# A change to a kernel

A Trainium2 kernel in Tile for eight cores. Each change is traced through the code before it is run; then its result is given, and at the end why.

## The inputs

From the reference program:

~~~python
D_MODEL = 1024
BATCH = 1
SEQ = 2048
DEPTH = 1
GRID_W = 64
CTX_LEN = 256
HEAD_DIM = 64
ATT_W = D_MODEL // 2
NA_HEADS = ATT_W // HEAD_DIM
NA_ROWS_MAX = 8
NA_COLS = 16
NA_QCOLS = 16
SG_W = D_MODEL // 4
SG_GROUPS = 4
SG_CHUNK = 128
CV_W = D_MODEL // 4
CV_GROUPS = 4
CV_KERNEL = 31
MIX_W = ATT_W + SG_W + CV_W
N_IN = 3 * ATT_W + 2 * SG_W + 2 * CV_W
D_FF = 256 * ((8 * D_MODEL // 3 + 255) // 256)
FFN_KERNEL = 3
EPS = 1e-6
NEG_INF = -1e30
kernel_name = "hybrid_natten_gmlp_conformer_dit"
_drawn_inputs = setup_float32
def setup_float32(seed: int = 0) -> dict:
    key = jax.random.key(0)
    ks = jax.random.split(key, 24)
    D = D_MODEL
    def n(k, shape, s):
        return jax.random.normal(k, shape, jnp.float32) * s
    return {
        "x": n(ks[0], (BATCH, SEQ, D), 1.0),
        "c": n(ks[1], (BATCH, D), 1.0),
        "ctx": n(ks[2], (BATCH, CTX_LEN, D), 1.0),
        "c_ctx": n(ks[3], (D,), 1.0),
        "ada_w": n(ks[4], (DEPTH, D, 6 * D), 0.5 * D ** -0.5),
        "ada_b": n(ks[5], (DEPTH, 6 * D), 0.02),
        "norm1_g": 1.0 + n(ks[6], (DEPTH, D), 0.05),
        "w_in": n(ks[7], (DEPTH, D, N_IN), D ** -0.5),
        "na_rpb": n(ks[8], (DEPTH, NA_HEADS, 2 * NA_ROWS_MAX - 1, 2 * NA_COLS - 1), 0.5),
        "sg_norm_g": 1.0 + n(ks[9], (DEPTH, SG_W), 0.05),
        "sg_norm_b": n(ks[10], (DEPTH, SG_W), 0.02),
        "sg_w": n(ks[11], (DEPTH, SG_GROUPS, SG_CHUNK, SG_CHUNK), SG_CHUNK ** -0.5),
        "sg_b": 1.0 + n(ks[12], (DEPTH, SG_GROUPS, SG_CHUNK), 0.1),
        "cv_w": n(ks[13], (DEPTH, CV_KERNEL, CV_W), CV_KERNEL ** -0.5),
        "cv_b": n(ks[14], (DEPTH, CV_W), 0.02),
        "cv_norm_g": 1.0 + n(ks[15], (DEPTH, CV_W), 0.05),
        "cv_norm_b": n(ks[16], (DEPTH, CV_W), 0.02),
        "w_out": n(ks[17], (DEPTH, MIX_W, D), MIX_W ** -0.5),
        "norm2_g": 1.0 + n(ks[18], (DEPTH, D), 0.05),
        "ffn_w_up": n(ks[19], (DEPTH, D, 2 * D_FF), D ** -0.5),
        "ffn_conv_w": n(ks[20], (DEPTH, FFN_KERNEL, D_FF), FFN_KERNEL ** -0.5),
        "ffn_conv_b": n(ks[21], (DEPTH, D_FF), 0.02),
        "ffn_w_down": n(ks[22], (DEPTH, D_FF, D), D_FF ** -0.5),
        "final_norm_g": 1.0 + n(ks[23], (D,), 0.05),
    }
def setup_float32(seed=0):
    import zlib
    import numpy as np
    out = dict(_drawn_inputs(seed))
    spreads = {}
    factors = {'ctx': 3.263,
     'norm1_g': 4.757,
     'na_rpb': 7.868,
     'sg_norm_g': 8.0,
     'sg_norm_b': 22.964,
     'sg_b': 5.053,
     'cv_b': 48.034,
     'cv_norm_g': 51.378,
     'cv_norm_b': 174.631,
     'norm2_g': 3.609,
     'ffn_conv_b': 26.999}
    for name, (base, spread) in spreads.items():
        noise = np.random.default_rng([zlib.crc32(name.encode()), seed]).standard_normal(out[name].shape)
        drawn = base * np.exp(spread * noise) if base else spread * noise
        out[name] = __import__('jax').numpy.asarray(drawn.astype(out[name].dtype))
    for name, factor in factors.items():
        out[name] = (out[name] * factor).astype(out[name].dtype)
    return out
def setup_inputs():
    return {k: jnp.asarray(v).astype(jnp.bfloat16) for k, v in setup_float32(0).items()}
~~~

## The kernel

This version passes the check below. Parts that the changes do not touch are left out, as marked.

~~~python
import contextlib
import numpy as np
import ml_dtypes
import concourse.bass as bass
import concourse.tile as tile
from concourse import mybir
from concourse.libnrt import (
    PhysicalAddress,
    get_dma_mask_from_physical,
    logical_to_physical_core_id,
)
F32 = mybir.dt.float32
BF = mybir.dt.bfloat16
ACT = mybir.ActivationFunctionType
ALU = mybir.AluOpType
AX = mybir.AxisListType
ALL = ("core_a", "core_b", "hbm")
NC8 = [list(range(8))]
HS = 664
def input_shard_spec():
    return {
        "ctx": (None, ALL, None),
    }
def _mask_table():
    m = np.zeros((8, 4, 32, 2, 12, 40), np.float32)
    for core in range(8):
        for rq in range(4):
            sr = min(max(4 * core + rq - 4, 0), 24)
            for half in range(2):
                for cq in range(32):
                    sc = min(max(half * 32 + cq - 8, 0), 48)
                    kr = 4 * core - 4 + np.arange(12)[:, None]
                    kc = 24 * half + np.arange(40)[None, :]
                    ok = (kr >= sr) & (kr < sr + 8) & (kc >= sc) & (kc < sc + 16)
                    m[core, rq, cq, half] = np.where(ok, 0.0, 1e30)
    return m.reshape(8, 128, 960).astype(ml_dtypes.bfloat16)
def _edge_table():
    e = np.ones((8, 128, 2), np.float32)
    e[0, :, 0] = 0.0
    e[7, :, 1] = 0.0
    return e
def _peer(arm, r):
    base = arm.logical - arm.logical % 8
    ph = logical_to_physical_core_id(base + r, arm.node_id_4, trn_type="TRN2")
    return PhysicalAddress.from_phys(ph, node_id=arm.node_id_4), get_dma_mask_from_physical(
        arm.pa.phys, ph
    )
def _pick(mask, n):
    es = [e for e in range(16) if mask >> e & 1][:n]
    assert len(es) == n, (hex(mask), n)
    return sum(1 << e for e in es)
def _two_masks(m1, m2):
    if bin(m1).count("1") <= bin(m2).count("1"):
        a = _pick(m1, 8)
        b = _pick(m2 & ~a, 8)
    else:
        b = _pick(m2, 8)
        a = _pick(m1 & ~b, 8)
    return a, b
LAT = {("pe", "dve"): 0.2, ("pe", "act"): 0.2, ("dve", "dve"): 0.12, ("act", "act"): 0.1}
class Sched:
    def __init__(self):
        self.t = {}
    def add(self, name, eng, dur, deps, prio, emit, alloc=None, until=(), ready=0.0):
        self.t[name] = (eng, dur, deps, prio, emit, alloc, until, ready)
    def order(self, prio=lambda n, p: p, caps=(("pT", 2), ("a", 1))):
        caps = dict(caps)
        end, free = {}, {}
        hist = {tag: [] for tag in caps}
        left, seq = dict(self.t), []
        ndep = {n: len(v[2]) for n, v in left.items()}
        users = {}
        for n, v in left.items():
            for d in v[2]:
                users.setdefault(d, []).append(n)
        avail = {n for n in left if not ndep[n]}
        base = {n: left[n][7] for n in avail}
        while left:
            best = {}
            for n in avail:
                eng, dur, deps, p, emit, alloc, until, ready = left[n]
                e = max(base[n], free.get(eng, 0.0))
                if alloc:
                    h = hist[alloc]
                    if len(h) >= caps[alloc]:
                        old = h[len(h) - caps[alloc]]
                        if any(u not in end for u in old):
                            continue
                        e = max(e, max(end[u] for u in old) + 0.1)
                best.setdefault(eng, []).append((e, -prio(n, p), n))
            assert best, ("stuck", sorted(left))
            pick = None
            for eng, c in best.items():
                m = min(x[0] for x in c)
                x = min((x for x in c if x[0] <= m + 0.02), key=lambda x: x[1:])
                if pick is None or x[0] < pick[0]:
                    pick = x
            e, _, n = pick
            eng, dur, deps, p, emit, alloc, until, ready = left.pop(n)
            avail.remove(n)
            end[n] = free[eng] = e + dur
            if alloc:
                hist[alloc].append(until)
            seq.append((e, n))
            for u in users.get(n, ()):
                ndep[u] -= 1
                if not ndep[u]:
                    avail.add(u)
                    ue = left[u][0]
                    base[u] = max(
                        [left[u][7]]
                        + [end[d] + (LAT.get((self.t[d][0], ue), 0.1)) for d in left[u][2]]
                    )
        return seq, end
    def run(self):
        for _, n in self.order()[0]:
            self.t[n][4]()
BIAS1, VL, ADA2, WG = 3.0, 3.0, 0.0, 0.0
ACT_CP = (1, 4, 7, 10, 13)
def kernel(tc, ins, outs):
    nc = tc.nc
    sp, act, dve, pool, pe = nc.sync, nc.scalar, nc.vector, nc.gpsimd, nc.tensor
    out = outs[0]
    x2d = ins["x"][0]
    ENG = mybir.EngineType
    mask_d = nc.inline_tensor(_mask_table(), name="mask_tab")
    edge_d = nc.inline_tensor(_edge_table(), name="edge_tab")
    ident_d = nc.inline_tensor(np.eye(128).astype(ml_dtypes.bfloat16), name="ident_tab")
    tab_d = nc.dram_tensor("rpb_tab", [32 * (8 * HS + 1)], BF)
    vd = nc.dram_tensor("v_rows", [768, 520], BF)
    outbuf = nc.dram_tensor("outbuf", [8, 256, 1024], BF)
    es = contextlib.ExitStack()
    with es:
        es.enter_context(tc.manual_schedule(engines={ENG.Pool, ENG.SP}))
        cp = es.enter_context(tc.sbuf_pool(name="const", bufs=1))
        AR = es.enter_context(tc.sbuf_pool(name="arena", bufs=1))
        tp = es.enter_context(tc.sbuf_pool(name="tmp", bufs=2))
        class Region:
            def __init__(self, base, size):
                self.cur, self.end = base, base + size
            def tile(self, shape, dt=BF, name="t"):
                n = int(np.prod(shape[1:])) * mybir.dt.size(dt)
                n = (n + 31) // 32 * 32
                off = self.cur
                self.cur += n
                assert self.cur <= self.end, (name, self.cur, self.end)
                return AR.tile(shape, dt, name=name, offset=off)
        def tmp(n=256, dt=F32):
            return tp.tile([128, 288], F32, tag="f", name="ftmp", bufs=6)[:, 0:n]
        K = 1024
        w_in = Region(0, 40 * K).tile([128, 8, 2560], BF, name="w_in")
        w_out = Region(40 * K, 16 * K).tile([128, 8, 1024], BF, name="w_out")
        diag = Region(64 * K, 16 * K).tile([128, 62, 128], BF, name="diag")
        ada2 = Region(80 * K, 8 * K).tile([128, 8, 512], BF, name="ada2")
        EA = Region(88 * K, 20 * K)
        A = Region(108 * K, 40 * K)
        mod_a1 = cp.tile([128, 8, 4], F32, name="mod_a1")
        mod_a2 = cp.tile([128, 8, 4], F32, name="mod_a2")
        kvc = cp.tile([128, 8, 8, 32], BF, name="kvc")
        kall = cp.tile([128, 3, 4, 256], BF, name="kall")
        eprev = cp.tile([128, 8], BF, name="eprev")
        enext = cp.tile([128, 8], BF, name="enext")
        cc = es.enter_context(
            tc.collective(
                replica_groups=NC8,
                shared_outs=[
                    mod_a1[:], mod_a2[:], kvc[:], kall[:], vd[:, :], eprev[:], enext[:],
                    outbuf[:, :, :],
# ... lines 169 to 174 left out
        rowsc = cp.tile([16, 128], BF, name="rowsc")
        rows0 = cp.tile([64, 128], BF, name="rows0")
        ident = cp.tile([128, 128], BF, name="ident")
# ... lines 178 to 180 left out
        xs = EA.tile([128, 2, 1024], BF, name="xs")
        xh = EA.tile([64, 1024], BF, name="xh")
        ada1 = EA.tile([128, 8, 256], BF, name="ada1")
        ada_src = ins["ada_w"][0].rearrange("(k p) c -> p k c", p=128)
        def load_x(j):
            sp.dma_start(out=xs[:, j, :], in_=x2d[bass.ds(spid * 256 + 128 * j, 128), :])
        def load_ada1(k):
            sp.dma_start(out=ada1[:, k : k + 4], in_=ada_src[:, k : k + 4, bass.ds(spid * 256, 256)])
# ... lines 189 to 198 left out
        rows2 = cp.tile([62, 128], BF, name="rows2")
        sp.dma_start(out=rows2[:], in_=ins["cv_w"][0].rearrange("k (a b) -> (k a) b", b=128))
        tb = A.tile([8, HS], BF, name="tb")
# ... lines 202 to 206 left out
        def load_win(lo):
            for k in range(8):
                sp.dma_start(out=w_in[:, k, lo : lo + 512], in_=win_src[:, k, lo : lo + 512])
        load_win(512)
        dve.tensor_scalar(out=tb[:], in0=tb[:], scalar1=-1.0, scalar2=None, op0=ALU.mult)
        sp.dma_start(
            out=bass.AP(tab_d, 0, [[HS, 8], [8 * HS + 1, 32], [1, HS]]),
# ... lines 214 to 216 left out
        mask = A.tile([128, 2, 480], BF, name="mask")
# ... lines 218 to 221 left out
        biash = [A.tile([128, 8, 736], BF, name=f"bias{i}") for i in range(2)]
        def load_bias(half):
            for rq in range(4):
                off = 32 + (3 - rq) * 40 + (7 if half else 15)
                sp.dma_start(
                    out=biash[half][
                        rq * 32 : rq * 32 + 32, :, half * 256 : half * 256 + 480
                    ],
                    in_=bass.AP(tab_d, off, [[8 * HS, 32], [HS, 8], [1, 480]]),
                )
# ... lines 232 to 234 left out
        rows1 = cp.tile([102, 128], BF, name="rows1")
# ... lines 236 to 243 left out
        sgw = A.tile([128, 4, 128], BF, name="sgw")
        sp.dma_start(out=sgw[:], in_=ins["sg_w"][0].rearrange("g p q -> p g q"))
        sng = A.tile([128, 256], BF, name="sng")
        snb = A.tile([128, 256], BF, name="snb")
        sp.dma_start(out=sng[:], in_=ins["sg_norm_g"][0:1, :].partition_broadcast(128))
        sp.dma_start(out=snb[:], in_=ins["sg_norm_b"][0:1, :].partition_broadcast(128))
        edge = cp.tile([128, 2], F32, name="edge")
        sp.dma_start(out=edge[:], in_=edge_d[bass.ds(spid, 1), :, :].rearrange("o p c -> (o p) c"))
        eps = cp.tile([128, 1], F32, name="eps")
        dve.memset(eps[:], 1e-6)
        junk = cp.tile([128, 1], F32, name="junk")
        act.activation(junk[:], eps[:], ACT.Tanh)
        ones = cp.tile([128, 128], BF, name="ones")
        dve.memset(ones[:], 1.0)
        bd = cp.tile([128, 128], BF, name="bd")
# ... lines 259 to 261 left out
        cen = cp.tile([128, 128], BF, name="cen")
        dve.tensor_tensor(out=cen[:], in0=ident[:], in1=bd[:], op=ALU.subtract)
        nhalf = cp.tile([128, 1], F32, name="nhalf")
        dve.memset(nhalf[:], -0.5)
        onesf = cp.tile([128, 128], F32, name="onesf")
        dve.memset(onesf[:], 1.0)
        bd2 = cp.tile([128, 2], BF, name="bd2")
# ... lines 269 to 271 left out
        ss = cp.tile([128, 3], F32, name="ss")
# ... lines 273 to 275 left out
        def mm_tile(shape, dt=F32, name="mm"):
            return ps.tile(shape, dt, tag="a", name=name, bufs=8)
        colsc = cp.tile([128, 16], F32, name="colsc")
# ... lines 279 to 281 left out
        th = cp.tile([128, 16], F32, name="th")
# ... lines 283 to 286 left out
        cs = cp.tile([128, 8, 2], BF, name="cs")
        dve.tensor_scalar(
            out=cs[:].rearrange("p k s -> p s k"),
            in0=th[:].rearrange("p (s k) -> p s k", s=2),
            scalar1=0.5, scalar2=None, op0=ALU.mult,
        )
        pm = mm_tile([128, 4])
# ... lines 294 to 299 left out
        mm1 = cp.tile([128, 4], F32, name="mm1")
        dve.tensor_copy(out=mm1[:], in_=pm[:])
        identf = cp.tile([128, 128], F32, name="identf")
        dve.tensor_copy(out=identf[:], in_=ident[:])
        xsq = EA.tile([128, 1024], BF, name="xsq")
        xsq2 = EA.tile([128, 1024], BF, name="xsq2")
# ... lines 306 to 314 left out
        rs1 = cp.tile([128, 3], F32, name="rs1")
        qz = cp.tile([128, 8, 256], BF, name="qz")
# ... lines 317 to 324 left out
        xT = cp.tile([128, 8, 320], BF, name="xT")
# ... lines 326 to 339 left out
        for j in range(3):
            n = 128 if j < 2 else 64
            dg = tmp(128)
            dve.tensor_scalar(
                out=dg, in0=identf[:], scalar1=rs1[:, j : j + 1], scalar2=None, op0=ALU.mult
            )
            pe.matmul(
                prs[:, j * 128 : j * 128 + n], lhsT=onesf[:], rhs=dg[:, 0:n], start=True, stop=True
            )
        RSb = EA.tile([128, 320], BF, name="RSb")
        act.copy(RSb[:], prs[:])
        xnT = EA.tile([128, 8, 320], BF, name="xnT")
# ... lines 352 to 356 left out
        cols0 = cp.tile([128, 64], F32, name="cols0")
# ... lines 358 to 360 left out
        cols2 = cp.tile([128, 62], F32, name="cols2")
        p2 = mm_tile([128, 62], BF)
        pe.transpose(p2[:], rows2[:], ident[0:62, 0:62])
        dve.tensor_scalar(out=cols2[:], in0=p2[:], scalar1=0.5, scalar2=None, op0=ALU.mult)
        mod1 = cp.tile([128, 16, 2], F32, name="mod1")
        dve.tensor_tensor(
# ... lines 367 to 369 left out
        A1 = cp.tile([128, 8, 2], F32, name="A1")
# ... lines 371 to 375 left out
        hT = A.tile([128, 8, 320], BF, name="hT")
# ... lines 377 to 391 left out
        def winmm(p, col, lo, hi):
            for k in range(8):
                pe.matmul(
                    p, lhsT=w_in[:, k, col : col + 128], rhs=hT[:, k, lo:hi],
                    start=(k == 0), stop=(k == 7),
                )
        kvc_m = A.tile([128, 8, 32], BF, name="kvc_m")
# ... lines 399 to 406 left out
        vown = cp.tile([128, 2, 520], BF, name="vown")
# ... lines 408 to 426 left out
        for i in range(62):
            dve.tensor_scalar(
                out=diag[:, i, :], in0=cen[:], scalar1=cols2[:, i : i + 1], scalar2=None,
                op0=ALU.mult,
            )
        def neighbours(sem, to_prev, to_next):
            for arm in tc.SwitchCoreId([ENG.Pool], n=256):
# ... lines 434 to 438 left out
                for m, pa_, lst in ((a, pp, to_prev), (b, pn, to_next)):
                    for src, dst in lst:
                        sub = _pick(m, 8 // len(lst))
                        m &= ~sub
                        trs.append(
                            bass.RemoteDMATransfer(
                                dma_engine_mask=sub, srcs=[src],
# ... lines 446 to 449 left out
        def vdv(i):
            return vd[256 * i : 256 * i + 256, :].rearrange("(j p) f -> p j f", p=128)
        EB = Region(88 * K, 20 * K)
        PTs = [EB.tile([128, 6, 128], BF, name=f"PT{i}") for i in range(3)]
        Pb = [EB.tile([128, 744], BF, name=f"P{i}") for i in range(3)]
        vL = [EB.tile([128, 4, 520], BF, name=f"vL{i}") for i in range(2)]
# ... lines 456 to 470 left out
        def load_v(half):
            for g in range(4):
                sp.dma_start(
                    out=vL[half][0:120, g, :],
                    in_=bass.AP(
                        vd, (192 * g + 24 * half) * 520, [[64 * 520, 3], [520, 40], [1, 520]]
                    ),
                )
        load_v(0)
        load_v(1)
        sgb = A.tile([128, 2, 128], BF, name="sgb")
# ... lines 482 to 492 left out
        def load_up(i):
            w = Region(up_off[i] * K, 8 * K).tile([128, 2, 8, 256], BF, name=f"w_up{i}")
            for s in (1, 0):
                for k in range(0, 8, 2):
                    sp.dma_start(
                        out=w[:, s, k : k + 2],
                        in_=up_src[:, k : k + 2, s * 2816 + i * 256 : s * 2816 + i * 256 + 256],
                    )
            w_up[i] = w
# ... lines 502 to 506 left out
        for t in range(4):
# ... lines 508 to 512 left out
            dve.tensor_scalar(
                out=qv[64:128, 2 * t + 1], in0=pq[64:128], scalar1=-0.125, scalar2=None,
                op0=ALU.mult,
            )
        vc = cp.tile([128, 2, 520], BF, name="vc")
        dve.memset(vc[:], 1.0)
        kc_v = kvc[:].rearrange("p t r c -> p t (r c)")
        uT = A.tile([128, 2, 256], BF, name="uT")
# ... lines 521 to 524 left out
        vn = A.tile([128, 2, 256], BF, name="vn")
        for j in range(2):
# ... lines 527 to 534 left out
            st = tp.tile([128, 6], F32, name="st", bufs=2)
            dve.bn_stats(st[:], gv)
            ag = tp.tile([128, 2], F32, name="ag", bufs=2)
            dve.bn_aggr(ag[:], st[:])
            dve.tensor_scalar(
                out=ag[:, 1:2], in0=ag[:, 1:2], scalar1=1e-6, scalar2=None, op0=ALU.add
            )
            rv = tp.tile([128, 1], F32, name="rv", bufs=2)
            pool.tensor_tensor(out=rv[:], in0=ag[:, 1:2], in1=nhalf[:], op=ALU.pow)
            gb = tp.tile([128, 256], BF, name="gb", bufs=2)
# ... lines 545 to 550 left out
        for half in range(2):
# ... lines 552 to 558 left out
        cols1 = cp.tile([128, 102], F32, name="cols1")
# ... lines 560 to 562 left out
        cvb = cp.tile([128, 2], BF, name="cvb")
        dve.tensor_copy(out=cvb[:], in_=cols1[:, 0:2])
        cvc = cp.tile([128, 2], F32, name="cvc")
        wsT = A.tile([128, 4, 128], BF, name="wsT")
# ... lines 567 to 570 left out
        hc = A.tile([128, 2, 288], BF, name="hc")
# ... lines 572 to 576 left out
        mixT = cp.tile([128, 8, 256], BF, name="mixT")
        yc = EB.tile([128, 2, 256], F32, name="yc")
        ycb = Region(108 * K, K).tile([128, 2, 256], BF, name="ycb")
        rsx = A.tile([128, 2, 4, 64], BF, name="rsx")
        vr = cp.tile([128, 2, 4], F32, name="vr")
        mod2 = cp.tile([128, 32], F32, name="mod2")
        A2 = cp.tile([128, 8], F32, name="A2")
        mm2 = cp.tile([128, 4], F32, name="mm2")
        x1T = Region(148 * K, 8 * K).tile([128, 8, 256], F32, name="x1T")
        sq2 = Region(156 * K, 4 * K).tile([128, 8, 256], BF, name="sq2")
        h2 = Region(160 * K, 5 * K).tile([128, 8, 258], BF, name="h2")
        esrc = cp.tile([128, 2, 8], BF, name="esrc")
        cvh = cp.tile([128, 4], F32, name="cvh")
        dve.tensor_scalar(out=cvh[:], in0=cols1[:, 2:6], scalar1=0.5, scalar2=None, op0=ALU.mult)
        ob_ = {}
        NU = 8
        def rt(shape, dt=F32, name="rt"):
            return ps2.tile(shape, dt, tag="pT", name=name, bufs=2)
        def at(shape, dt=F32, name="at"):
            return ps2.tile(shape, dt, tag="a", name=name, bufs=1)
        def hv(ap, half):
            return ap.rearrange("p (r a c) -> p a r c", a=2, c=32)[:, half]
        def hc_(ap):
            return ap.rearrange("p (r c) -> p r c", c=32)
        L = Sched()
        add = L.add
        def S_(n):
# ... lines 604 to 606 left out
            S = psS.tile([128, 1024], F32, tag="S", name="S", bufs=2)
# ... lines 608 to 616 left out
        def TTR_(n):
            half, h = n // 8, n % 8
            s0_ = 256 if half else 32
            S = ob_["S", n]
            mn = tp.tile([128, 1], F32, name="mn", bufs=4)
            dve.tensor_tensor_reduce(
                out=S[:, s0_ : s0_ + 736], in0=S[:, s0_ : s0_ + 736],
                in1=biash[half][:, h, :], scale=1.0,
                scalar=3e38, op0=ALU.add, op1=ALU.min, accum_out=mn[:],
            )
            ob_["mn", n] = mn
        def EXP_(n):
            s0_ = 256 if n // 8 else 32
            act.activation(
                Pb[n % 3][:, 0:736], ob_.pop(("S", n))[:, s0_ : s0_ + 736], ACT.Exp,
                bias=ob_.pop(("mn", n))[:], scale=-1.0,
            )
        def T_(n):
            P = Pb[n % 3]
            l0, x0 = (256, 0) if n // 8 else (0, 480)
            pT = rt([128, 6, 128], BF, name="pT")
            for i in range(6):
                o = l0 + 120 * i if i < 4 else x0 + 128 * (i - 4)
                pe.transpose(pT[:, i, :], P[:, o : o + 128], ident[:])
            ob_["pT", n] = pT
        def CP_(n, on_act):
            pT = ob_.pop(("pT", n))
            if on_act:
                act.copy(PTs[n % 3][:], pT[:])
            else:
                dve.tensor_copy(out=PTs[n % 3][:], in_=pT[:])
        def PV_(n):
            half, h = n // 8, n % 8
            if h % 4 == 0:
                ob_["oq"] = ps2.tile([128, 4, 65], F32, tag="oq", name="oq", bufs=1)
            oq, PT = ob_["oq"], PTs[n % 3]
            for i in range(6):
                kk = 120 if i < 4 else 128
                vt = vL[half][0:120, i] if i < 4 else vc[:, i - 4]
                pe.matmul(
                    oq[:, h % 4, :], lhsT=PT[0:kk, i, :], rhs=vt[:, h * 65 : h * 65 + 65],
                    start=(i == 0), stop=(i == 5),
                )
        def ATT_(q):
            oq = ob_["oq"]
            att = tp.tile([128, 4, 64], BF, name="att", bufs=2)
            rc = tp.tile([128, 4], F32, name="rc", bufs=2)
            dve.reciprocal(rc[:], oq[:, :, 64])
            dve.tensor_tensor(
                out=att[:], in0=oq[:, :, 0:64], in1=rc[:].unsqueeze(2).broadcast_to([128, 4, 64]),
                op=ALU.mult,
            )
            ob_["att", q] = att
        def PA_(q):
            att = ob_.pop(("att", q))
            pA = rt([128, 2, 128], BF, name="pA")
            for i in range(2):
                pe.transpose(
                    pA[:, i, :], att[:, 2 * i : 2 * i + 2, :].rearrange("p h e -> p (h e)"), ident[:]
                )
            ob_["pA", q] = pA
        def MIX_(q):
            half, t0_ = q // 2, q % 2 * 2
            act.copy(
                mixT[:, t0_ : t0_ + 2, :].rearrange("p t (r c) -> p t r c", c=64)[
                    :, :, :, half * 32 : half * 32 + 32
                ],
                ob_.pop(("pA", q))[:].rearrange("p t (r c) -> p t r c", c=32),
            )
        for h in range(8):
            add(
                f"bias{h}", "pool", 1.04, [], 90 - h,
                lambda h=h: pool.tensor_tensor(
                    out=biash[1][:, h, 256:736], in0=biash[1][:, h, 256:736], in1=mask[:, 1],
                    op=ALU.add,
                ),
                ready=BIAS1,
            )
        for n in range(16):
            add(f"S{n}", "pe", 0.33, [f"E{n-2}"] if n > 1 else [], 100 - n * 0.1, lambda n=n: S_(n))
            add(
                f"R{n}", "dve", 0.85, [f"S{n}"] + ([f"bias{n-8}"] if n > 7 else []), 80 - n * 0.1,
                lambda n=n: TTR_(n),
            )
            add(
                f"E{n}", "act", 0.76, [f"R{n}"] + ([f"T{n-3}"] if n > 2 else []), 85 - n * 0.1,
                lambda n=n: EXP_(n),
            )
            add(
                f"T{n}", "pe", 0.36, [f"E{n}"], 90 - n * 0.1, lambda n=n: T_(n), alloc="pT",
                until=[f"C{n}"],
            )
            on_act = n in ACT_CP
            add(
                f"C{n}", "act" if on_act else "dve", 0.69 if on_act else 0.46,
                [f"T{n}"] + ([f"V{n-3}"] if n > 2 else []), 88 - n * 0.1,
                lambda n=n, a=on_act: CP_(n, a),
            )
            q = n // 4
            add(
                f"V{n}", "pe", 0.19, [f"C{n}"] + ([f"ATT{q-1}"] if n % 4 == 0 and q else []),
                86 - n * 0.1, lambda n=n: PV_(n), ready=VL if n < 8 else VL + 2,
            )
            if n % 4 == 3:
                add(f"ATT{q}", "dve", 0.56, [f"V{n}"], 95, lambda q=q: ATT_(q))
                add(f"PA{q}", "pe", 0.14, [f"ATT{q}"], 95, lambda q=q: PA_(q), alloc="pT", until=[f"MIX{q}"])
                add(f"MIX{q}", "act", 0.27, [f"PA{q}"], 90, lambda q=q: MIX_(q))
        def MM2_(i):
            if i == 0:
                ob_["pm2"] = rt([128, 4], name="pm2")
            for k in range(8):
                pe.matmul(
                    ob_["pm2"][:, i : i + 1], lhsT=ada2[:, k, i * 128 : (i + 1) * 128],
                    rhs=cs[:, k, 0:1], start=(k == 0), stop=(k == 7),
                )
        def MS2_():
            dve.tensor_copy(out=mm2[:], in_=ob_.pop("pm2")[:])
        def MB2_():
            ob_["inc"] = cc.remote_dma_broadcast_einops(
                mod_a2[:], mm2[:], remote_sem=s_m2, repeat="R p c -> S p R c"
            )
        def MF2_():
            dve.tensor_tensor(
                out=mod2[:], in0=mod_a2[:].rearrange("p r c -> p (r c)"), in1=cols0[:, 16:48],
                op=ALU.add,
            )
            dve.scalar_tensor_tensor(
                out=A2[:], in0=mod2[:, 16:24], scalar=1.0, in1=cols0[:, 56:64], op0=ALU.add,
                op1=ALU.mult,
            )
        for i in range(4):
            add(
                f"MM{i}", "pe", 0.21, [f"MM{i-1}"] if i else [], 55, lambda i=i: MM2_(i),
                alloc="pT" if i == 0 else None, until=["MS"], ready=ADA2,
            )
        add("MS", "dve", 0.08, ["MM3"], 70, MS2_)
        add("MB", "pool", 0.3, ["MS"], 95, MB2_)
        add(
            "MW", "pool", 0.1, ["MB", "bias7"], 50,
            lambda: cc.wait_inc(s_m2, ob_["inc"], acquire=[mod_a2[:]]),
        )
        add("MF", "dve", 0.22, ["MW"], 40, MF2_)
        cen_mm = {}
        def G_(t, i):
            if i == 0:
                ob_["pg", t] = at([128, 288], name="pg")
            for k in range(4 * i, 4 * i + 4):
                pe.matmul(
                    ob_["pg", t][:], lhsT=w_in[:, k, 2304 + t * 128 : 2432 + t * 128],
                    rhs=hT[:, k, 0:288], start=(k == 0), stop=(k == 7),
                )
        def GT_(t):
            sg_ = tmp(288)
            act.activation(sg_, ob_.pop(("pg", t))[:], ACT.Tanh, scale=0.5)
            ob_["sg", t] = sg_
        def AA_(t, i):
            if i == 0:
                ob_["pa", t] = at([128, 288], name="pa")
            for k in range(4 * i, 4 * i + 4):
                pe.matmul(
                    ob_["pa", t][:], lhsT=w_in[:, k, 2048 + t * 128 : 2176 + t * 128],
                    rhs=hT[:, k, 0:288], start=(k == 0), stop=(k == 7),
                )
        def HC_(t):
            sg_, pa = ob_.pop(("sg", t)), ob_.pop(("pa", t))
            for lo, hi, o in ((0, 256, 16), (256, 272, 0), (272, 288, 272)):
                dve.scalar_tensor_tensor(
                    out=hc[:, t, o : o + hi - lo], in0=sg_[:, lo:hi], scalar=1.0, in1=pa[:, lo:hi],
                    op0=ALU.add, op1=ALU.mult,
                )
            for o, e in ((0, 0), (272, 1)):
                dve.tensor_scalar(
                    out=hc[:, t, o : o + 16], in0=hc[:, t, o : o + 16], scalar1=edge[:, e : e + 1],
                    scalar2=None, op0=ALU.mult,
                )
        def CV_(t, i0, i1):
            if i0 == 0:
                ob_["cv", t] = at([128, 256], name="cv")
            for i in range(i0, i1):
                pe.matmul(
                    ob_["cv", t][:], lhsT=diag[:, 2 * i + t, :], rhs=hc[:, t, 1 + i : 257 + i],
                    start=(i == 0), stop=(i == 30),
                )
        def CC_():
            ob_["cc"] = rt([128, 2], name="cc")
            pe.matmul(ob_["cc"][:], lhsT=cen[:], rhs=cvb[:], start=True, stop=True)
        def CCE_():
            dve.tensor_copy(out=cvc[:], in_=ob_.pop("cc")[:])
        def YS_(t):
            act.activation(ycb[:, t, :], ob_["cv", t][:], ACT.Square, bias=cvc[:, t : t + 1])
        def YC_(t):
            act.activation(yc[:, t, :], ob_.pop(("cv", t))[:], ACT.Identity, bias=cvc[:, t : t + 1])
        def G2_(t):
            p = ob_["g2", t] = rt([128, 2, 2], name="g2")
            for j in range(2):
                pe.matmul(
                    p[:, j, :], lhsT=ycb[:, t, j * 128 : j * 128 + 128], rhs=bd2[:], start=True,
                    stop=True,
                )
        def G2E_(t):
            dve.tensor_scalar(
                out=vr[:, t, :], in0=ob_.pop(("g2", t))[:].rearrange("p a b -> p (a b)"),
                scalar1=1e-6, scalar2=None, op0=ALU.add,
            )
        def G2P_(t):
            pool.tensor_tensor(
                out=vr[:, t, :], in0=vr[:, t, :], in1=nhalf[:].broadcast_to([128, 4]), op=ALU.pow
            )
            pool.tensor_copy(
                out=rsx[:, t], in_=vr[:, t, :].unsqueeze(2).broadcast_to([128, 4, 64])
            )
        def G3_(t):
            p = ob_["g3", t] = rt([128, 2, 128], name="g3")
            rv_ = rsx[:, t].rearrange("p (a g) e -> p a (g e)", g=2)
            for a in range(2):
                pe.matmul(p[:, a, :], lhsT=rv_[:, a, :], rhs=ident[:], start=True, stop=True)
        def G3E_(t):
            dve.tensor_tensor(
                out=yc[:, t, :], in0=yc[:, t, :],
                in1=ob_.pop(("g3", t))[:].rearrange("p a c -> p (a c)"), op=ALU.mult,
            )
        def G3P_(t):
            pool.tensor_scalar(
                out=yc[:, t, :], in0=yc[:, t, :], scalar1=cvh[:, t : 1 + t],
                scalar2=cvh[:, 2 + t : 3 + t], op0=ALU.mult, op1=ALU.add,
            )
        def G3T_(t):
            act.activation(ycb[:, t, :], yc[:, t, :], ACT.Tanh)
        def G3F_(t):
            dve.scalar_tensor_tensor(
                out=mixT[:, 6 + t, :], in0=ycb[:, t, :], scalar=1.0, in1=yc[:, t, :], op0=ALU.add,
                op1=ALU.mult,
            )
        for t in range(2):
            for i in range(2):
                pre = [f"G{t}_0"] if i else ([f"cv0_{NCV-1}"] if False else [])
                add(
                    f"G{t}_{i}", "pe", 0.6, pre, 60 - t, lambda t=t, i=i: G_(t, i),
                    alloc="a" if i == 0 else None, until=[f"GT{t}"], ready=WG,
                )
                add(
                    f"A{t}_{i}", "pe", 0.6, [f"A{t}_0"] if i else [f"G{t}_1"], 59.5 - t,
                    lambda t=t, i=i: AA_(t, i), alloc="a" if i == 0 else None, until=[f"HC{t}"],
                )
            add(f"GT{t}", "act", 0.3, [f"G{t}_1"], 87, lambda t=t: GT_(t))
            add(f"HC{t}", "dve", 0.85, [f"A{t}_1", f"GT{t}"], 82, lambda t=t: HC_(t))
            cuts = list(range(0, 31, 2)) + [31]
            nc_ = len(cuts) - 1
            for i in range(nc_):
                pre = [f"cv{t}_{i-1}"] if i else [f"HC{t}"]
                add(
                    f"cv{t}_{i}", "pe", 0.132 * (cuts[i + 1] - cuts[i]), pre, 40 - t,
                    lambda t=t, a=cuts[i], b=cuts[i + 1]: CV_(t, a, b),
                    alloc="a" if i == 0 else None, until=[f"YC{t}"],
                )
            add(f"YS{t}", "act", 0.36, [f"cv{t}_{nc_-1}", "CCE"], 86, lambda t=t: YS_(t))
            add(f"YC{t}", "act", 0.36, [f"YS{t}"], 86, lambda t=t: YC_(t))
            add(f"G2_{t}", "pe", 0.05, [f"YS{t}"], 89, lambda t=t: G2_(t), alloc="pT", until=[f"G2E{t}"])
            add(f"G2E{t}", "dve", 0.08, [f"G2_{t}"], 85, lambda t=t: G2E_(t))
            add(f"G2P{t}", "pool", 1.45, [f"G2E{t}"], 95, lambda t=t: G2P_(t))
            add(f"G3_{t}", "pe", 0.15, [f"G2P{t}"], 89, lambda t=t: G3_(t), alloc="pT", until=[f"G3E{t}"])
            add(f"G3E{t}", "dve", 0.35, [f"G3_{t}", f"YC{t}"], 84, lambda t=t: G3E_(t))
            add(f"G3P{t}", "pool", 0.55, [f"G3E{t}"], 95, lambda t=t: G3P_(t))
            add(f"G3T{t}", "act", 0.32, [f"G3P{t}"], 84, lambda t=t: G3T_(t))
            add(f"G3F{t}", "dve", 0.35, [f"G3T{t}"], 81, lambda t=t: G3F_(t))
        add("CC", "pe", 0.03, [], 50, CC_, alloc="pT", until=["CCE"])
        add("CCE", "dve", 0.08, ["CC"], 60, CCE_)
        def SG_(t):
            p = ob_["sgp", t] = rt([128, 2, 128], name="sgp")
            for j in range(2):
                for g in range(2):
                    pe.matmul(
                        p[g * 64 : g * 64 + 64, j, :],
                        lhsT=vn[:, j, (2 * t + g) * 64 : (2 * t + g) * 64 + 64],
                        rhs=wsT[:, 2 * t + g, :], start=True, stop=True,
                    )
        def SE_(t):
            mx = ob_["mx", t] = tmp()
            dve.tensor_tensor(
                out=mx.rearrange("p (a b) -> p a b", a=2), in0=ob_.pop(("sgp", t))[:],
                in1=sgb[:, t, :].unsqueeze(1).broadcast_to([128, 2, 128]), op=ALU.add,
            )
        def SP_(t):
            pool.tensor_tensor(
                out=mixT[:, 4 + t, :], in0=ob_.pop(("mx", t)), in1=uT[:, t, :], op=ALU.mult
            )
        for t in range(2):
            add(
                f"SG{t}", "pe", 0.25, [], 35 - t, lambda t=t: SG_(t), alloc="pT", until=[f"SE{t}"],
                ready=10,
            )
            add(f"SE{t}", "dve", 0.35, [f"SG{t}"], 70, lambda t=t: SE_(t))
            add(f"SP{t}", "pool", 0.63, [f"SE{t}"], 40, lambda t=t: SP_(t))
        def W_(half, t):
            p = ob_["W", half, t] = rt([128, 128], name="W")
            for n, k in enumerate((4, 5, 6, 7, 0, 1, 2, 3)):
                pe.matmul(
                    p[:], lhsT=w_out[:, k, t * 128 : t * 128 + 128], rhs=hv(mixT[:, k, :], half),
                    start=(n == 0), stop=(n == 7),
                )
        def X_(half, t):
            dve.scalar_tensor_tensor(
                out=hv(x1T[:, t, :], half), in0=hc_(ob_.pop(("W", half, t))[:]),
                scalar=mod2[:, t : t + 1], in1=hv(xT[:, t, 0:256], half), op0=ALU.mult, op1=ALU.add,
            )
        def Q_(half, t):
            act.activation(
                hc_(sq2[:, t, half * 128 : half * 128 + 128]), hv(x1T[:, t, :], half), ACT.Square
            )
        def N_(half):
            p = ob_["N", half] = at([128, 1], name="N2")
            for t in range(8):
                pe.matmul(
                    p[:], lhsT=sq2[:, t, half * 128 : half * 128 + 128], rhs=ones[:, 0:1],
                    start=(t == 0), stop=(t == 7),
                )
        def NV_(half):
            v2 = ob_["v2", half] = tp.tile([128, 1], F32, name="v2", bufs=2)
            dve.tensor_scalar(
                out=v2[:], in0=ob_.pop(("N", half))[:], scalar1=1.0 / 1024, scalar2=1e-6,
                op0=ALU.mult, op1=ALU.add,
            )
        def NP_(half):
            v2 = ob_["v2", half]
            pool.tensor_tensor(out=v2[:], in0=v2[:], in1=nhalf[:], op=ALU.pow)
        def ND_(half):
            dg = ob_["dg", half] = tmp(128)
            dve.tensor_scalar(
                out=dg, in0=identf[:], scalar1=ob_["v2", half][:], scalar2=None, op0=ALU.mult
            )
        def NR_(half):
            rs2 = ob_["rs2", half] = at([128, 128], name="R2")
            pe.matmul(rs2[:], lhsT=onesf[:], rhs=ob_["dg", half], start=True, stop=True)
        def HT_(half, t):
            ht = ob_["ht", half, t] = tmp(128)
            dve.scalar_tensor_tensor(
                out=hc_(ht), in0=hv(x1T[:, t, :], half), scalar=A2[:, t : t + 1],
                in1=hc_(ob_["rs2", half][:]), op0=ALU.mult, op1=ALU.mult,
            )
        def H2_(half, t):
            act.activation(
                hv(h2[:, t, 1:257], half), hc_(ob_.pop(("ht", half, t))), ACT.Identity,
                bias=mod2[:, 8 + t : 9 + t],
            )
        def ES_(half):
            dve.tensor_copy(out=esrc[:, half, :], in_=h2[:, :, 256 if half else 1])
        def u_tile(shape, name):
            return ob_["psU"].tile(shape, F32, tag="U", name=name, bufs=4)
        def U_(half, f):
            if (half, f) == (0, 0):
                pSx.close()
                ob_["psU"] = es.enter_context(tc.psum_pool(name="psU", bufs=4, reuse_waits="tile"))
            if half == 0 and f % 2 == 0:
                ob_["U", f // 2] = u_tile([128, 2, 256], "Ub")
            for k in range(8):
                pe.matmul(
                    hv(ob_["U", f // 2][:, f % 2, :], half),
                    lhsT=w_up[f // 2][:, 1, k, (f % 2) * 128 : (f % 2) * 128 + 128],
                    rhs=hv(h2[:, k, 1:257], half), start=(k == 0), stop=(k == 7),
                )
        for half in range(2):
            mixd = [f"MIX{2*half}", f"MIX{2*half+1}", "SP0", "SP1", "G3F0", "G3F1"]
            for t in range(8):
                add(
                    f"W{half}{t}", "pe", 0.48, mixd, 34 - 10 * half - t * 0.1,
                    lambda half=half, t=t: W_(half, t), alloc="pT", until=[f"X{half}{t}"],
                )
                add(
                    f"X{half}{t}", "dve", 0.27, [f"W{half}{t}", "MF"], 76, lambda half=half, t=t: X_(half, t)
                )
                add(f"Q{half}{t}", "act", 0.2, [f"X{half}{t}"], 70, lambda half=half, t=t: Q_(half, t))
            add(
                f"N{half}", "pe", 0.18, [f"Q{half}{t}" for t in range(8)], 83,
                lambda half=half: N_(half), alloc="a", until=[f"NV{half}"],
            )
            add(f"NV{half}", "dve", 0.08, [f"N{half}"], 83, lambda half=half: NV_(half))
            add(f"NP{half}", "pool", 0.52, [f"NV{half}"], 95, lambda half=half: NP_(half))
            add(f"ND{half}", "dve", 0.2, [f"NP{half}"], 83, lambda half=half: ND_(half))
            add(
                f"NR{half}", "pe", 0.26, [f"ND{half}"], 88, lambda half=half: NR_(half), alloc="a",
                until=[f"HT{half}7"],
            )
            for t in range(8):
                add(f"HT{half}{t}", "dve", 0.27, [f"NR{half}"] + ([f"HT{half}{t-1}"] if t else []), 77, lambda half=half, t=t: HT_(half, t))
                add(f"H{half}{t}", "act", 0.3, [f"HT{half}{t}"] + (["SILU"] if half else []), 71, lambda half=half, t=t: H2_(half, t))
            add(f"ES{half}", "dve", 0.08, [f"H{half}{t}" for t in range(8)], 90, lambda half=half: ES_(half))
            for f in range(NU):
                pre = [f"H{half}{t}" for t in range(8)] + [f"E15"]
                if half or f:
                    pre.append(f"U{half}{f-1}" if f else f"U0{NU-1}")
                add(f"U{half}{f}", "pe", 0.46, pre, 15 - 5 * half - f * 0.1, lambda half=half, f=f: U_(half, f))
        add(
            "SILU", "act", 1.4, ["E15", "G3T0", "G3T1"] + [f"H0{t}" for t in range(8)], 60,
            lambda: act.activation(junk[:], eps[:], ACT.Silu),
        )
        dn_src = ins["ffn_w_down"][0].rearrange("(f p) c -> p f c", p=128)
        w_dn = {}
        def load_dn(i, reg):
            w = reg.tile([128, 2, 1024], BF, name=f"w_dn{i}")
            for f in range(2):
                sp.dma_start(out=w[:, f, :], in_=dn_src[:, 2 * i + f, :])
            w_dn[i] = w
        mtx = tc.manual_schedule(engines={ENG.PE, ENG.DVE, ENG.Activation, ENG.Pool, ENG.SP})
        mtx.__enter__()
        add("LU", "sp", 0.1, ["A1_1"], 10, lambda: [load_up(i) for i in range(1, 6)])
        add("LV", "sp", 0.1, ["LU", "cv1_15"], 10, lambda: [load_up(i) for i in range(6, 9)])
        L.run()
        for i in range(9, 11):
            load_up(i)
        Breg = Region(88 * K, 60 * K)
        hff = Breg.tile([128, 22, 256], BF, name="hff")
        for i in range(11):
            load_dn(i, Breg)
        neighbours(s_e, [(esrc[:, 0, :], enext[:])], [(esrc[:, 1, :], eprev[:])])
        cc.wait_inc(s_e, 16, acquire=[eprev[:], enext[:]])
        Ub = [ob_["U", i] for i in range(4)]
        gtags = [("pT", 2), ("pT", 2), ("oq", 1), ("a", 1)]
        Gs = {}
        def gate(f, lo, hi):
            w, cw = w_up[f // 2], (f % 2) * 128
            if f not in Gs:
                tg, nb = gtags[f % 4]
                Gs[f] = ps2.tile([128, 258], F32, tag=tg, name="G", bufs=nb)
            G = Gs[f]
            o, r = (G[:, lo:hi], h2[:, :, lo:hi]) if lo < hi else (
                G[:, 0:258:257], h2[:, :, 0:258:257]
            )
            for k in range(8):
                pe.matmul(
                    o, lhsT=w[:, 0, k, cw : cw + 128], rhs=r[:, k, :], start=(k == 0), stop=(k == 7)
                )
        tq = {}
        def ffn_a(f):
            G = Gs.pop(f)
# ... lines 1051 to 1062 left out
        def ffn_b(f):
            s0 = tmp()
            act.activation(s0, tq.pop(f), ACT.Silu)
            dve.tensor_tensor(out=hff[:, f, :], in0=Uf[f], in1=s0, op=ALU.mult)
        Uf = {f: Ub[f // 2][:, f % 2, :] for f in range(NU)}
        gate(0, 1, 257)
        gate(1, 1, 257)
        dve.tensor_scalar(
            out=h2[:, :, 0], in0=eprev[:], scalar1=edge[:, 0:1], scalar2=None, op0=ALU.mult
        )
        dve.tensor_scalar(
            out=h2[:, :, 257], in0=enext[:], scalar1=edge[:, 1:2], scalar2=None, op0=ALU.mult
        )
        gate(0, 0, 0)
        gate(1, 0, 0)
        LAG = 10
# ... lines 1079 to 1100 left out
        obs = [
            Region(156 * K, 2 * K).tile([128, 1024], BF, name="ob0"),
            Region(158 * K, 2 * K).tile([128, 1024], BF, name="ob1"),
            Region(4 * K, 2 * K).tile([128, 1024], BF, name="ob2"),
# ... lines 1105 to 1108 left out
        def down(q, t, lo, hi):
            o, n = parts[q]
            if lo == 0:
                Ds[q, t] = u_tile([128, 128], "D")[:, 0:n]
            for f in range(lo, hi):
                pe.matmul(
                    Ds[q, t], lhsT=w_dn[f // 2][:, f % 2, t * 128 : t * 128 + 128],
                    rhs=hff[:, f, o : o + n], start=(f == 0), stop=(f == 21),
                )
        def post_a(q, t):
# ... lines 1119 to 1126 left out
            sqo = reg.tile([128, 128], BF, name="sqo")
            xg = reg.tile([128, 128], BF, name="xg")
            act.activation(sqo[:, 0:n], x2, ACT.Square)
            dve.tensor_scalar(
                out=xg[:, 0:n], in0=x2, scalar1=cols1[:, 94 + t : 95 + t], scalar2=None,
                op0=ALU.mult,
            )
            Ds[q, t] = (sqo, xg)
        def post_b(q, t):
            o, n = parts[q]
            if t == 0:
                if q % 2 == 0:
                    Q[q] = [ps2.tile([128, 512], BF, tag="pT", name="pt", bufs=2) for _ in range(2)]
                else:
                    pt = ps2.tile([128, 1024], BF, tag="a", name="pt", bufs=1)
                    Q[q] = [pt[:, 0:512], pt[:, 512:1024]]
                Q[q].append(ps2.tile([128, 1], F32, tag="oq", name="pss", bufs=1))
            sqo, xg = Ds.pop((q, t))
            pt = Q[q][t // 4]
            pss = Q[q][2]
# ... lines 1147 to 1152 left out
        def finish(q):
            o, n = parts[q]
            pt0, pt1, pss = Q.pop(q)
            ob = obs[q]
            rso = tp.tile([128, 1], F32, name="rso", bufs=2)
            act.activation(rso[0:n], pss[0:n], ACT.Sqrt, bias=eps[0:n], scale=1.0 / 1024)
            dve.reciprocal(rso[0:n], rso[0:n])
            dve.tensor_scalar(
                out=ob[0:n, 0:512], in0=pt0[0:n, :], scalar1=rso[0:n], scalar2=None, op0=ALU.mult
            )
            act.activation(ob[0:n, 512:1024], pt1[0:n, :], ACT.Copy, scale=rso[0:n])
# ... lines 1164 to 1195 left out
        for q in range(3):
            for t in range(3 if q == 0 else 0, 8):
                down(q, t, 0, 22)
                post_a(q, t)
                todo.append((q, t))
                while len(todo) > 2:
                    post_b(*todo.pop(0))
        for it in todo:
            post_b(*it)
        mtx.__exit__(None, None, None)
~~~

## The check

Each version is built for the chip and then run in the instruction-level simulator with its race detector on. The run must end, and the outputs must be finite and agree with the reference within bounds. A version can fail by a data race, a semaphore race, a deadlock, NaN or inf, wrong values, a read of memory that it has not written, or a refusal by the build. The simulator fills memory that was never written with NaN and refuses most reads of bytes that still belong to an earlier tile. Tile gives a tile its slot at its first write; tiles of one tag take their slots in the order in which the code first writes them, while other ready work may be reordered; a deadlock over slots is found when the kernel is built.

## Change 1, to the kernel above

~~~diff
--- before.py
+++ after.py
@@ -57,66 +57,39 @@
         b = _pick(m2, 8)
         a = _pick(m1 & ~b, 8)
     return a, b
-LAT = {("pe", "dve"): 0.2, ("pe", "act"): 0.2, ("dve", "dve"): 0.12, ("act", "act"): 0.1}
 class Sched:
     def __init__(self):
         self.t = {}
-    def add(self, name, eng, dur, deps, prio, emit, alloc=None, until=(), ready=0.0):
-        self.t[name] = (eng, dur, deps, prio, emit, alloc, until, ready)
-    def order(self, prio=lambda n, p: p, caps=(("pT", 2), ("a", 1))):
-        caps = dict(caps)
-        end, free = {}, {}
-        hist = {tag: [] for tag in caps}
-        left, seq = dict(self.t), []
-        ndep = {n: len(v[2]) for n, v in left.items()}
-        users = {}
-        for n, v in left.items():
-            for d in v[2]:
-                users.setdefault(d, []).append(n)
-        avail = {n for n in left if not ndep[n]}
-        base = {n: left[n][7] for n in avail}
-        while left:
-            best = {}
-            for n in avail:
-                eng, dur, deps, p, emit, alloc, until, ready = left[n]
-                e = max(base[n], free.get(eng, 0.0))
-                if alloc:
-                    h = hist[alloc]
-                    if len(h) >= caps[alloc]:
-                        old = h[len(h) - caps[alloc]]
-                        if any(u not in end for u in old):
-                            continue
-                        e = max(e, max(end[u] for u in old) + 0.1)
-                best.setdefault(eng, []).append((e, -prio(n, p), n))
-            assert best, ("stuck", sorted(left))
-            pick = None
-            for eng, c in best.items():
-                m = min(x[0] for x in c)
-                x = min((x for x in c if x[0] <= m + 0.02), key=lambda x: x[1:])
-                if pick is None or x[0] < pick[0]:
-                    pick = x
-            e, _, n = pick
-            eng, dur, deps, p, emit, alloc, until, ready = left.pop(n)
-            avail.remove(n)
-            end[n] = free[eng] = e + dur
-            if alloc:
-                hist[alloc].append(until)
-            seq.append((e, n))
-            for u in users.get(n, ()):
-                ndep[u] -= 1
-                if not ndep[u]:
-                    avail.add(u)
-                    ue = left[u][0]
-                    base[u] = max(
-                        [left[u][7]]
-                        + [end[d] + (LAT.get((self.t[d][0], ue), 0.1)) for d in left[u][2]]
-                    )
-        return seq, end
+    def add(self, name, eng, dur, deps, prio, emit, **kw):
+        self.t[name] = (deps, emit)
     def run(self):
-        for _, n in self.order()[0]:
-            self.t[n][4]()
-BIAS1, VL, ADA2, WG = 3.0, 3.0, 0.0, 0.0
-ACT_CP = (1, 4, 7, 10, 13)
+        order = ORDER.split()
+        assert sorted(order) == sorted(self.t)
+        done = set()
+        for n in order:
+            deps, emit = self.t[n]
+            assert done.issuperset(deps), (n, deps)
+            emit()
+            done.add(n)
+BIAS1 = VL = ADA2 = WG = 0.0
+ACT_CP = (0, 1, 4, 6, 7, 9, 12, 15)
+ORDER = (
+    "S0 CC MM0 R0 S1 MM1 G1_0 CCE R1 E0 MM2 G1_1 E1 S2 T0 bias3 R2 GT1 MM3 S3 C0 G0_0 MS R3 "
+    "bias7 E2 T1 G0_1 C1 bias2 S4 GT0 V0 T2 R4 E3 bias6 A0_0 C2 E4 T3 A0_1 MB C3 bias5 T4 HC0 "
+    "S6 S5 bias4 V1 R6 A1_0 C4 bias0 V2 R5 A1_1 E6 V3 LU SG0 HC1 MW E5 bias1 S8 T6 SE0 cv1_0 C6 "
+    "MF S7 SP0 ATT0 cv1_1 T5 R7 cv1_2 PA0 cv1_3 MIX0 C5 V4 cv1_4 E7 R8 cv1_5 V5 cv1_6 T7 E8 "
+    "cv1_7 V6 cv1_8 C7 T8 cv1_9 C8 S10 cv1_10 R10 S9 cv1_11 SG1 R9 cv1_12 E10 V7 cv1_13 SE1 "
+    "cv1_14 E9 T10 ATT1 SP1 cv1_15 S12 LV C10 YS1 T9 R12 YC1 V8 PA1 C9 S11 cv0_0 R11 MIX1 cv0_1 "
+    "V9 E12 G2_1 cv0_2 G2E1 V10 G2P1 cv0_3 E11 S14 cv0_4 R14 T12 cv0_5 C12 S13 T11 R13 cv0_6 "
+    "E14 G3_1 cv0_7 C11 cv0_8 E13 cv0_9 G3E1 T14 G3P1 cv0_10 S15 G3T1 cv0_11 R15 T13 cv0_12 V11 "
+    "C13 cv0_13 E15 cv0_14 C14 cv0_15 ATT2 T15 YS0 G3F1 G2_0 YC0 V12 G2E0 V13 C15 G2P0 V14 V15 "
+    "PA2 ATT3 MIX2 G3_0 PA3 G3E0 MIX3 G3P0 G3T0 G3F0 W07 W02 X07 W04 Q07 X02 W00 Q02 X04 W05 "
+    "Q04 X00 W06 Q00 X05 W03 Q05 X06 W01 Q06 X03 W17 Q03 X01 W13 Q01 X17 N0 Q17 W16 X13 NV0 Q13 "
+    "NP0 W14 X16 W15 Q16 ND0 X14 NR0 Q14 X15 W11 HT00 Q15 W12 H00 HT01 X11 H01 HT02 W10 Q11 X12 "
+    "H02 HT03 Q12 X10 H03 HT04 Q10 H04 HT05 H05 HT06 H06 HT07 H07 N1 NV1 U00 SILU ES0 NP1 U01 "
+    "ND1 NR1 U02 HT10 U03 H10 HT11 H11 HT12 U04 H12 HT13 U05 H13 HT14 H14 HT15 U06 H15 HT16 U07 "
+    "H16 HT17 H17 ES1 U10 U11 U12 U13 U14 U15 U16 U17 "
+)
 def kernel(tc, ins, outs):
     nc = tc.nc
     sp, act, dve, pool, pe = nc.sync, nc.scalar, nc.vector, nc.gpsimd, nc.tensor
@@ -714,7 +687,7 @@
             )
             q = n // 4
             add(
-                f"V{n}", "pe", 0.19, [f"C{n}"] + ([f"ATT{q-1}"] if n % 4 == 0 and q else []),
+                f"V{n}", "pe", 0.19, [f"C{n}"] + ([f"V{n-1}"] if n else []) + ([f"ATT{q-1}"] if n % 4 == 0 and q else []),
                 86 - n * 0.1, lambda n=n: PV_(n), ready=VL if n < 8 else VL + 2,
             )
             if n % 4 == 3:
@@ -997,7 +970,7 @@
                 until=[f"HT{half}7"],
             )
             for t in range(8):
-                add(f"HT{half}{t}", "dve", 0.27, [f"NR{half}"] + ([f"HT{half}{t-1}"] if t else []), 77, lambda half=half, t=t: HT_(half, t))
+                add(f"HT{half}{t}", "dve", 0.27, [f"NR{half}"] + ([f"HT{half}{t-1}"] if t else []) + ([f"H{half}{t-3}"] if t > 2 else []), 77, lambda half=half, t=t: HT_(half, t))
                 add(f"H{half}{t}", "act", 0.3, [f"HT{half}{t}"] + (["SILU"] if half else []), 71, lambda half=half, t=t: H2_(half, t))
             add(f"ES{half}", "dve", 0.08, [f"H{half}{t}" for t in range(8)], 90, lambda half=half: ES_(half))
             for f in range(NU):
~~~

### Trace

1. Hunks in order.
 - `Sched` loses `LAT`, `order` and all timing. `add` keeps `(deps, emit)`, and `run` walks the literal `ORDER` with two asserts.
 - `BIAS1`, `VL`, `ADA2` and `WG` become 0.0. `ACT_CP` becomes (0,1,4,6,7,9,12,15), which moves PSUM to `PTs` copies between ScalarE and VectorE.
 - `V{n}` gains a dependency on `V{n-1}` (tag oq). `HT{half}{t}` gains one on `H{half}{t-3}` (tag f).
 - The emission order touches tags pT (2), a (1), S (2), oq (1), mn (4) and f (6), the fixed tiles `Pb`, `PTs`, `diag` and `w_in`, and semaphore `s_m2`.

2. Does the name assert hold? `cuts` is 0,2,...,30 plus 31, so `nc_` is 16 and the names are cv_0 to cv_15. `ORDER` has sixteen for each t. The W set is 07 02 04 00 05 06 03 01 and 17 13 16 14 15 11 12 10, eight per half. U00 to U07, U10 to U17, H, HT, Q and X are complete, as are bias 3,7,2,6,5,4,0,1. `**kw` swallows `alloc`, `until` and `ready`; `NCV` sits in a branch under `if False` and is never evaluated. The lists match.

3. Does `done.issuperset(deps)` hold?
 - First trips: S0, R0, S1, R1, E0, E1, S2 (needs E0), T0, R2, S3 (needs E1), C0. Each precedes its user.
 - The first swap is S6 S5. S6 needs E4 and S5 needs E3; both are emitted. R6 comes before R5. E6 needs T3 and E5 needs T2, both present.
 - C6 needs T6 and V3; C5 needs T5 and V2. V4 needs C4, V3 and ATT0, all earlier.
 - Middle: R8 needs bias0, R10 bias2, R9 bias1, R12 bias4, R11 bias3. E12 needs T9, E11 needs T8, C12 needs V9. All hold.
 - Last: E14 needs T11, C14 needs V11, E15 needs T12, C15 needs V12; then V13, V14, V15, ATT3.
 - New HT edges: HT03 follows H00, HT04 follows H01, HT13 follows H10. W07 follows SP0, SP1, G3F0, G3F1, MIX0 and MIX1.
 The second assert holds too.

4. Do the swapped heads corrupt the three-way buffers? E writes `Pb[n % 3]`: E6 overwrites `Pb[0]` after T3 read it, and E5 `Pb[2]` after T2. C6 writes `PTs[0]` after V3, C5 writes `PTs[2]` after V2. Each overwrite is emitted after the old reader, so the tracked dependency points the right way. `ob_["oq"]` is one shared name: V0 creates it, ATT0 reads it after V3, V4 replaces it after ATT0. The `V{n-1}` edge stops V5 from meeting the wrong tile, and each head's six matmuls finish their group before the next start.

5. Tag S, two slots, in write order 0,1,2,3,4,6,5,8,7,10,9,12,11,14,13,15. S6 takes S3's slot (E3 emitted), S5 takes S4's (E4), S8 takes S6's (E6), S7 takes S5's (E5), S15 takes S14's (E14). `mn` follows R order with few live against 4 slots. `pSx.close()` runs in U00, after E15.

6. Tag pT, two slots. Could a third tile come before the last PE write of an older one? The delicate case is `pm2`, written by MM0 to MM3.
 - CC, MM0, then T0 takes CC's slot after CCE. T1 takes pm2's slot; MM3 and MS are already emitted.
 - SG0 follows C3, T6 follows C4, T5 follows SE0, PA0 follows C6.
 - T7 follows C5, T8 MIX0, SG1 C7, T10 C8, T9 SE1, PA1 C10, G2_1 C9.
 - T12 follows MIX1, T11 G2E1, G3_1 C12, T14 C11, T13 G3E1, T15 C14, G2_0 C13.
 - PA2 follows C15, G3_0 G2E0, PA3 MIX2, W07 G3E0, W02 MIX3; then each W follows the X two back, ending with W10 after X11.
 Nothing circular appears.

7. Tag a, one slot: G1, GT1, G0, GT0, A0, HC0, A1, HC1, cv1, YC1, cv0, YC0, N0, NV0, NR0, HT07, N1, NV1, NR1. Every successor comes after the reader. Tag f: GT1, GT0, SE0, SE1, ND0, HT00, then HT01 reuses a slot whose tile was consumed long before.

8. Pool: MB follows MS, and MW follows MB with every core sending before it waits. `acquire=[mod_a2[:]]` covers MF's read. bias1 sits behind MW, yet no core's MB depends on bias1, so no cross-core cycle arises.

9. ScalarE copies for n = 0, 6, 9, 12, 15: it may read PSUM, bf16 at element alignment, as the Trainium skill's PSUM page states, and it writes SBUF. Legal.

10. LU follows A1_1. By then G1, G0, A0 and A1 are all emitted, so reloading memory of `w_in` comes after every `w_in` read.

11. LV needs `cv1_15`. In the old priorities (`40 - t`) cv0 ran ahead of cv1. Now cv1 is first: `cv1_15 S12 LV ... cv0_0` up to `cv0_15`. CV_ for t=0 reads `diag[:, 2 * i + t, :]` after `load_up(6..8)` is emitted. `up_off` is left out, so the overlap is not shown, though three 8 KiB tiles would exactly fill `diag` plus `ada2` (64K to 88K). Suppose they do overlap: is diag destroyed before cv0 reads it?

12. These are distinct tiles of the arena. A tile's release depends on all its accessors, cv0's matmuls included, and the new tile gets its bytes only at its first write. So the SP DMA for whichever of these tiles lies on `diag` is held until cv0_15 has read `diag`. Could that wait close a cycle? On SP later weight loads and the output stores stand behind LV; `load_v(0)` and `load_v(1)` are before it. cv0 needs `hc` (HC0), `diag` and the a slot from YC1, none supplied by SP after LV. Readers of w_up6 to w_up8 come after cv0. The cost is a later load, not a cycle.

13. U and SILU: U00 comes after H07 and E15, and U10 after U07 and H17. Strided halves share a bank, but each start clears bits, not data, so finished columns survive. `hv(h2[:, :, 1:257])` is fully written for that half by the H entries.

14. ffn_a, finish, neighbours, post_a and post_b are partly left out; no edited line lies in them.

15. Weighing: the asserts hold, tag slots turn over in order, and no wait cycle shows. The riskiest access is cv0's read of `diag` after LV is emitted; the release of `diag`, which depends on all accessors, closes it if the regions overlap. The remaining doubt is whether such an overlay accepts a late reader of the old tile. The forecast is a pass.

Verdict before the run: it passes the check (chance of passing: 76 in 100).

### Result

The version passed the check.

## Why change 1 passed

A near version read memory that it had not written, or went out of bounds:

~~~text
concourse.bass_interp.WorkerFailure: Worker process crashed during simulation: 1 (exit code 1), 2 (exit code 1), 3 (exit code 1), 4 (exit code 1), 5 (exit code 1), 6 (exit code 1), 7 (exit code 1), 8 (exit code 1)
Worker 1 raised RuntimeError: Attempt to read data for psum tensor oq_1668 (id: 80) accessed memory that's potentially conflicting with
- oq_1468 (line 624, id: 65)
(The other workers' errors are in this exception's `raised`, and on stderr.)
~~~

From that version to this one (the hunks that bear on the fault; one other is left out):

~~~diff
--- before.py
+++ after.py
@@ -73,21 +73,21 @@
             done.add(n)
 BIAS1 = VL = ADA2 = WG = 0.0
-ACT_CP = (2, 4, 5, 6, 8, 9, 10, 11)
+ACT_CP = (0, 1, 4, 6, 7, 9, 12, 15)
 ORDER = (
-    "G0_0 S0 G0_1 R0 CC S1 GT0 MM0 CCE E0 R1 A0_0 MM1 A0_1 bias2 E1 T0 HC0 S3 bias5 MM2 S2 R3 "
-    "MM3 G1_0 bias7 MS C0 E3 T1 G1_1 R2 bias6 T3 GT1 C1 S5 E2 bias4 A1_0 R5 V0 A1_1 bias1 C3 T2 "
-    "LU HC1 S4 C2 bias3 V3 V1 R4 cv0_0 E5 SG0 bias0 cv0_1 SE0 V2 E4 cv0_2 ATT0 SG1 cv0_3 SP0 "
-    "SE1 PA0 cv0_4 MIX0 MB T4 SP1 cv0_5 C4 S6 MW cv0_6 MF T5 R6 cv0_7 C5 V4 S7 cv0_8 E6 R7 V5 "
-    "cv0_9 cv0_10 S8 E7 cv0_11 R8 T6 S9 C6 cv0_12 R9 T7 E8 cv0_13 V6 C7 cv0_14 E9 S10 cv0_15 V7 "
-    "R10 T8 YS0 S11 YC0 T9 ATT1 C8 cv1_0 R11 cv1_1 C9 PA1 cv1_2 V8 E10 cv1_3 G2_0 V9 cv1_4 G2E0 "
-    "G2P0 MIX1 S12 E11 cv1_5 R12 T10 cv1_6 C10 T11 cv1_7 S13 E12 cv1_8 R13 G3_0 cv1_9 C11 S14 "
-    "cv1_10 G3E0 E13 V10 R14 cv1_11 G3P0 V11 cv1_12 G3T0 T13 ATT2 E14 S15 C13 cv1_13 PA2 R15 "
-    "cv1_14 MIX2 T14 cv1_15 T12 C14 LV YS1 V13 G3F0 E15 G2_1 V14 G2E1 C12 G2P1 YC1 T15 V12 C15 "
-    "G3_1 V15 G3E1 ATT3 G3P1 PA3 G3T1 MIX3 G3F1 W01 W00 X01 W04 Q01 X00 W03 Q00 X04 W07 Q04 X03 "
-    "Q03 W05 X07 W02 Q07 X05 W06 Q05 X02 W12 Q02 X06 Q06 W10 X12 N0 Q12 W11 X10 NV0 Q10 NP0 W16 "
-    "X11 W14 Q11 ND0 X16 NR0 Q16 X14 W17 HT00 Q14 W13 H00 HT01 X17 H01 HT02 W15 Q17 X13 H02 "
-    "HT03 Q13 X15 H03 HT04 Q15 H04 HT05 H05 HT06 H06 HT07 N1 H07 NV1 SILU U00 ES0 NP1 U01 ND1 "
-    "NR1 U02 HT10 U03 H10 HT11 H11 HT12 U04 H12 HT13 U05 H13 HT14 H14 HT15 U06 H15 HT16 U07 H16 "
-    "HT17 H17 ES1 U10 U11 U12 U13 U14 U15 U16 U17 "
+    "S0 CC MM0 R0 S1 MM1 G1_0 CCE R1 E0 MM2 G1_1 E1 S2 T0 bias3 R2 GT1 MM3 S3 C0 G0_0 MS R3 "
+    "bias7 E2 T1 G0_1 C1 bias2 S4 GT0 V0 T2 R4 E3 bias6 A0_0 C2 E4 T3 A0_1 MB C3 bias5 T4 HC0 "
+    "S6 S5 bias4 V1 R6 A1_0 C4 bias0 V2 R5 A1_1 E6 V3 LU SG0 HC1 MW E5 bias1 S8 T6 SE0 cv1_0 C6 "
+    "MF S7 SP0 ATT0 cv1_1 T5 R7 cv1_2 PA0 cv1_3 MIX0 C5 V4 cv1_4 E7 R8 cv1_5 V5 cv1_6 T7 E8 "
+    "cv1_7 V6 cv1_8 C7 T8 cv1_9 C8 S10 cv1_10 R10 S9 cv1_11 SG1 R9 cv1_12 E10 V7 cv1_13 SE1 "
+    "cv1_14 E9 T10 ATT1 SP1 cv1_15 S12 LV C10 YS1 T9 R12 YC1 V8 PA1 C9 S11 cv0_0 R11 MIX1 cv0_1 "
+    "V9 E12 G2_1 cv0_2 G2E1 V10 G2P1 cv0_3 E11 S14 cv0_4 R14 T12 cv0_5 C12 S13 T11 R13 cv0_6 "
+    "E14 G3_1 cv0_7 C11 cv0_8 E13 cv0_9 G3E1 T14 G3P1 cv0_10 S15 G3T1 cv0_11 R15 T13 cv0_12 V11 "
+    "C13 cv0_13 E15 cv0_14 C14 cv0_15 ATT2 T15 YS0 G3F1 G2_0 YC0 V12 G2E0 V13 C15 G2P0 V14 V15 "
+    "PA2 ATT3 MIX2 G3_0 PA3 G3E0 MIX3 G3P0 G3T0 G3F0 W07 W02 X07 W04 Q07 X02 W00 Q02 X04 W05 "
+    "Q04 X00 W06 Q00 X05 W03 Q05 X06 W01 Q06 X03 W17 Q03 X01 W13 Q01 X17 N0 Q17 W16 X13 NV0 Q13 "
+    "NP0 W14 X16 W15 Q16 ND0 X14 NR0 Q14 X15 W11 HT00 Q15 W12 H00 HT01 X11 H01 HT02 W10 Q11 X12 "
+    "H02 HT03 Q12 X10 H03 HT04 Q10 H04 HT05 H05 HT06 H06 HT07 H07 N1 NV1 U00 SILU ES0 NP1 U01 "
+    "ND1 NR1 U02 HT10 U03 H10 HT11 H11 HT12 U04 H12 HT13 U05 H13 HT14 H14 HT15 U06 H15 HT16 U07 "
+    "H16 HT17 H17 ES1 U10 U11 U12 U13 U14 U15 U16 U17 "
 )
 def kernel(tc, ins, outs):
@@ -688,5 +688,5 @@
             q = n // 4
             add(
-                f"V{n}", "pe", 0.19, [f"C{n}"] + ([f"ATT{q-1}"] if n % 4 == 0 and q else []),
+                f"V{n}", "pe", 0.19, [f"C{n}"] + ([f"V{n-1}"] if n else []) + ([f"ATT{q-1}"] if n % 4 == 0 and q else []),
                 86 - n * 0.1, lambda n=n: PV_(n), ready=VL if n < 8 else VL + 2,
             )
~~~

The place where the near version broke is the accumulator of the attention output. `PV_` makes a new tile only `if h % 4 == 0`, and keeps it under the single name `ob_["oq"]`, tag oq, `bufs=1`. Heads 4q+1 to 4q+3 write whatever tile that name holds when they are emitted.

The near order breaks the last group: `V13` and `V14` are emitted before `V12`. Their `V` entries depended only on `C13` and `C14`, so the assert passed. They wrote the tile made by `V8`, already read by `ATT2`. `V12` then made a fresh tile and `V15` filled one more column block. `ATT3` reads all four blocks, two of them unwritten in the new tile, so their bytes still belong to an older oq tile. The message names exactly such a pair, `oq_1668` against `oq_1468`; likely these are the tiles of `V12` and `V8`. The rule is from the message and the check: most reads of bytes that still belong to an earlier tile are refused.

This version adds `[f"V{n-1}"] if n else []`, and its `ORDER` emits V0 to V15 in rising number. With that edge the near order would stop at the assert on `V3`, emitted before `V1` and `V2` (not run).

On a chip. No chip run of this version is shown, and a pass in the simulator leaves that open.

The trace in hindsight. The forecast was right. Step 4 decided it: one shared `ob_["oq"]`, replaced by `V4` after `ATT0`, with the `V{n-1}` edge holding the order. It did not run the last group, where the near order failed; there V12, V13, V14, V15 and ATT3 follow in order.

Step 8 is false where it weighs a cycle from "bias1 sits behind MW": `cc.wait_inc` by default holds no engine; later accesses of `mod_a2`, as in `MF`, wait.

Steps 10 to 12 rested on the left-out `up_off`. The pass shows LV ahead of cv0 is accepted; it does not show whether w_up6 to w_up8 overlay `diag`. The final step ranked that first, ahead of oq. Other recounted slot orders hold.

To carry over. When a fixed emission order replaces a scheduler, check every entry that reaches a tile through a shared name set by a sibling: the entry that creates the tile must be emitted before its other writers, by a stated dependency and in the list itself.
